# A change to a kernel

A Trainium2 kernel in raw Bass. Each change is traced through the code before it is run; then its result is given, and at the end why.

## The inputs

From the reference program:

~~~python
D_MODEL = 1024
BATCH = 1
SEQ = 512
DEPTH = 2
CHUNK = 64
Q_BLOCK = 128
EPS = 1e-6
ML_HEADS = 4
ML_HD = 256
ML_W = ML_HEADS * ML_HD
ML_CONV = 4
GLA_HEADS = 4
GLA_DK = 64
GLA_DV = 128
GLA_WK = GLA_HEADS * GLA_DK
GLA_W = GLA_HEADS * GLA_DV
GLA_RANK = 16
GLA_TAU = 16.0
DSA_HEADS = 4
DSA_HD = 128
DSA_W = DSA_HEADS * DSA_HD
IDX_HEADS = 8
IDX_DIM = 64
TOPK_MAX = 256
REL_BUCKETS = 32
REL_MAX_DIST = 128
D_MIX = ML_W + GLA_W + DSA_W
COLUMN_LAYOUT = (
    ('ml_q', ML_W), ('ml_k', ML_W), ('ml_v', ML_W), ('ml_o', ML_W), ('ml_z', ML_W),
    ('ml_i', ML_HEADS), ('ml_f', ML_HEADS),
    ('gla_q', GLA_WK), ('gla_k', GLA_WK), ('gla_v', GLA_W), ('gla_a', GLA_RANK), ('gla_r', GLA_W),
    ('dsa_q', DSA_W), ('dsa_k', DSA_W), ('dsa_v', DSA_W), ('dsa_z', DSA_W),
    ('idx_q', IDX_HEADS * IDX_DIM), ('idx_k', IDX_DIM), ('idx_w', IDX_HEADS),
)
N_IN = sum(width for _, width in COLUMN_LAYOUT)
DEPTH_2 = 1
RWKV_HEAD_DIM = 64
DECAY_LORA = 64
N_DIR = 2
def setup_inputs(seed=0):
    out = dict(first_inputs(seed))
    for name, value in second_inputs(seed + 1).items():
        if name != "x":
            out[name + "_2"] = value
    return out
def setup_inputs(seed=0):
    import zlib
    import numpy as np
    out = dict(_drawn_inputs(seed))
    spreads = {}
    factors = {'ml_conv_b': 6.492,
     'ml_b_i': 64.0,
     'ml_norm_g': 3.843,
     'gla_b_a': 8.0,
     'gla_norm_g': 6.122,
     'dsa_q_g': 8.0,
     'dsa_k_g': 8.0,
     'rel_bias': 5.349,
     'rwkv_w2_2': 22.35,
     'rwkv_a2_2': 8.0,
     'rwkv_k_k_2': 16.924,
     'rwkv_k_a_2': 3.056,
     'rwkv_ln_w_2': 15.224,
     'rwkv_ln_b_2': 64.0,
     'da_lq2_2': 3.403,
     'da_lk2_2': 6.97,
     'da_subln_w_2': 12.445,
     'norm_ple_2': 200.0,
     'da_lq1_2': 3.726,
     'da_lk1_2': 3.182,
     'norm_ffn_2': 3.507,
     'rwkv_r_k_2': 3.645}
    for name, (base, spread) in spreads.items():
        noise = np.random.default_rng([zlib.crc32(name.encode()), seed]).standard_normal(out[name].shape)
        drawn = base * np.exp(spread * noise) if base else spread * noise
        out[name] = jnp.asarray(drawn.astype(out[name].dtype))
    for name, factor in factors.items():
        out[name] = (out[name] * factor).astype(out[name].dtype)
    return out
~~~

## The kernel

This version passes the check below. Parts that the changes do not touch are left out, as marked.

~~~python
from contextlib import ExitStack, contextmanager
import math
import concourse.bass as bass
from concourse import mybir
F32 = mybir.dt.float32
F32R = mybir.dt.float32r
ALU = mybir.AluOpType
ACT = mybir.ActivationFunctionType
AX_X = mybir.AxisListType.X
P = 128
S = 512
T = S // P
# ... lines 13 to 15 left out
CHUNK = 64
PER_HEADS = 4
AHEAD_AT = 4
NCH = S // CHUNK
# ... lines 20 to 49 left out
for _n, _w in (("ident", 128), ("ones", 128), ("halves", 128), ("causal", 128), ("chunk_incl_f", 128),
# ... lines 51 to 60 left out
        self.eng, self.sem, self.n = eng, sem, 0
# ... lines 62 to 67 left out
def stage(nc, *names):
    STAGES[0] += 1
    sems = {n: nc.alloc_semaphore(name=f"{n}_{STAGES[0]}") for n in names}
# ... lines 71 to 74 left out
def by_tile(x):
# ... lines 76 to 93 left out
def turns(n):
    for _ in range(n):
        yield
# ... lines 97 to 103 left out
def product_stage(nc, m, weights, units, splits=(), all_first=False, side=None, banks=NB, norm=None, begun=None, begun_split=NSPLIT, ahead=(), late=(), held=(), stores=(), scaled=None, arrive=(), arrivals=None, constants=()):
# ... lines 105 to 113 left out
    bank, before, last_in = [], [], {}
    for u in units:
        for n, _ in enumerate(u["jobs"]):
# ... lines 117 to 131 left out
    side = side or Side([], *[(lambda eng, sem: iter(())) for _ in range(3)])
    loads = norm or ()
    with stage(nc, *side.names, *(arrivals.names if arrivals else ()), "loaded", "xn_ready", "mm_ready", "tile_free", "granule_used", "act_evac", "dve_evac", "dve_own", "high_ready", "low_ready", "x_high", "late", "stored",
# ... lines 135 to 139 left out
        def _(sp):
# ... lines 141 to 167 left out
        def _(pe):
            g = 0
            beside = side.tensor(pe, sem)
            for u, unit in enumerate(units):
                for n in range(unit["granules"]):
# ... lines 173 to 180 left out
                    if unit.get("by_tile"):
# ... lines 182 to 217 left out
            for _ in beside:
                pass
        @block.scalar
        def _(act):
# ... lines 222 to 262 left out
            for _ in beside:
                pass
        @block.gpsimd
        def _(pool):
# ... lines 267 to 276 left out
        def _(dve):
            own = Chain(dve, sem["dve_own"])
            if arrivals:
                for _ in arrivals.vector(dve, sem):
                    pass
            beside = side.vector(dve, sem)
            if scaled:
# ... lines 284 to 298 left out
                for _ in lead:
# ... lines 300 to 314 left out
            for _ in beside:
# ... lines 316 to 349 left out
def head_norms(nc, m, items, width, post, rs, eps=None):
    with stage(nc, "sq_ready", "sum_ready", "log_ready", "rstd_ready", "tile_done", "dve_own") as (block, sem):
        g = len(items[0])
        @block.scalar
        def _(act):
# ... lines 355 to 366 left out
        def _(pe):
# ... lines 368 to 373 left out
        def _(dve):
# ... lines 375 to 379 left out
def norm_side(m, name, items, width, post, squares, rs, bank, starts, ready, order):
    sq, total, log, rstd, own_n = (f"{name}_{n}" for n in ("sq", "sum", "log", "rstd", "own"))
# ... lines 382 to 452 left out
def arrival_sides(m, name, bank, gain, xn, squares):
    done, high, low, sq, added, total, log, rstd = (f"{name}_{n}" for n in ("xn", "high", "low", "sq", "added", "sum", "log", "rstd"))
# ... lines 455 to 503 left out
    nothing = lambda eng, sem: iter(())
    return Side([], nothing, lead_scalar, lead_vector), Side([done, high, low, sq, added, total, log, rstd], tensor, scalar, nothing)
def renormalise_side(m, name, gain, xn, at, inner, jobs):
    done, high, low = (f"{name}_{n}" for n in ("again", "again_high", "again_low"))
# ... lines 508 to 535 left out
def scaled_side(m, name, bank, ends, counts, gain, xn, keep=None, loads=0):
    sq, taken, pair, total, log, rstd, done, high, low = (f"{name}_{n}" for n in ("sq", "taken", "pair", "sum", "log", "rstd", "xn", "high", "low"))
# ... lines 538 to 709 left out
def mlstm_gates(m, bank, jobs_before_qk, dve_base=0):
# ... lines 711 to 757 left out
    def tensor(pe, sem):
# ... lines 759 to 761 left out
        for j in range(T):
            last = pe.matmul(m.ps[:, bank, j * ML_H:(j + 1) * ML_H], u[:, j * P:(j + 1) * P], m.ident[0:ML_H, 0:ML_H],
# ... lines 764 to 783 left out
def mlstm_side(m, after, act_jobs, dve_jobs, flips=0):
# ... lines 785 to 946 left out
def gla_side(m, banks, qkv_jobs, act_jobs):
# ... lines 948 to 954 left out
    def tensor(pe, sem):
# ... lines 956 to 961 left out
        for i in range(2):
            pe.wait_ge(sem["scaled"], 2 * i + 2)
            for t in range(T):
                ins = pe.transpose(AB[i][:, t * P:(t + 1) * P], k[:, i, t * P:(t + 1) * P], m.ident)
            ins.then_inc(sem["gla_tr_ready"], 1)
        def chunk_pair(r):
            for c in range(2 * r, min(2 * r + 2, NCH - 1)):
# ... lines 969 to 982 left out
        def read(c):
            pe.wait_ge(sem["state_ready"], c)
            for h in range(GLA_H):
                up = 64 * (h % 2)
                ins = pe.matmul(o[h][:, c * CHUNK:(c + 1) * CHUNK], state[up:up + 64, c % 4, h // 2, :],
                                q[up:up + 64, h // 2, c * CHUNK:(c + 1) * CHUNK], start=False, stop=(c == NCH - 1))
# ... lines 989 to 1007 left out
        for r in range(1, NCH // 2):
# ... lines 1009 to 1012 left out
        read(NCH - 1)
# ... lines 1014 to 1021 left out
    def vector(dve, sem):
# ... lines 1023 to 1046 left out
        for h in range(GLA_H):
            dve.wait_ge(sem["attn_ready"], h + 1)
            dve.tensor_tensor(by_tile(attn[:, h, :]), by_tile(o[h]), four(m.chunk_incl_f), ALU.mult).then_inc(sem["attn_masked"], 1)
        for r in range(NCH // 2):
            dve.wait_ge(sem["kv_ready"], min(2 * r + 2, NCH - 1))
            for c in range(2 * r, min(2 * r + 2, NCH - 1)):
# ... lines 1053 to 1073 left out
            own.wait()
            dve.tensor_tensor(m.yT[:, 8 + h, :], x, m.yT[:, 8 + h, :], ALU.mult).then_inc(sem["gla_out"], 1)
    def scalar(act, sem):
        own = Chain(act, sem["gla_act"])
        yield
        for i in range(2):
            act.wait_ge(sem["gla_abs_ready"], i + 1)
            own.op(act.activation(ek[:, i, :], ek[:, i, :], ACT.Exp, scale=-1.0))
        own.wait()
        for i in range(2):
            act.activation(ek[:, i, :], ek[:, i, :], ACT.Ln, bias=1.0).then_inc(sem["gla_log_ready"], 1)
        yield
        for i in range(2):
            act.wait_ge(sem["gla_cum_ready"], i + 1)
            act.activation(ek[:, i, :], eq[:, i, :], ACT.Exp, scale=-1.0 / 16).then_inc(sem["gla_exp_ready"], 1)
            act.wait_ge(sem["gla_exp_ready"], 2 * i + 1)
            act.activation(eq[:, i, :], eq[:, i, :], ACT.Exp, scale=1.0 / 16).then_inc(sem["gla_exp_ready"], 1)
        yield
        for i in range(2):
            act.wait_ge(sem["gla_tr_ready"], i + 1)
            act.activation(ktok[:, i, :], AB[i], ACT.Copy).then_inc(sem["copied"], 1)
        yield from turns(6)
        act.wait_ge(sem["read_done"], NCH - 1)
        for h in range(GLA_H):
            act.activation(z[:, h % 2, :] if h < 2 else ek[:, h % 2, :], o[h], ACT.Square).then_inc(sem["gla_sq"], 1)
        yield
        for h in range(GLA_H):
            if h % 2 == 0:
                yield
            act.wait_ge(sem["gla_sum"], h + 1)
            act.activation(m.gla_rs[:, h, :], AB[h % 2], ACT.Ln, bias=m.eps, scale=1.0 / 128).then_inc(sem["gla_log"], 1)
        yield
        act.wait_ge(sem["gla_log"], GLA_H)
        for h in range(GLA_H):
            act.activation(m.gla_rs[:, h, :], m.gla_rs[:, h, :], ACT.Exp, scale=-0.5).then_inc(sem["gla_rstd"], 1)
    return Side(["gla_z_ready", "gla_abs_ready", "gla_log_ready", "gla_cum_ready", "gla_exp_ready", "scaled", "gla_tr_ready", "gla_act", "gla_dve",
                 "copied", "attn_ready", "attn_masked", "kv_ready", "state_ready", "read_done", "gla_sq", "gla_sum",
                 "gla_log", "gla_rstd", "gla_out"], tensor, scalar, vector)
# ... lines 1112 to 1117 stand in the diff
    q, k = m.dsa_q, m.dsa_k
    qg, kg = m.c1("dsa_qg", 1), m.c1("dsa_kg", 1)
    def post(dve, own, i, x, rstd):
        own.op(dve.scalar_tensor_tensor(out=x, in0=x, scalar=(qg if i < DSA_H else kg), in1=rstd, op0=ALU.mult, op1=ALU.mult))
    def ready(act, sem, i):
        act.wait_ge(sem["act_evac"], q_jobs + i + 1)
    return norm_side(m, "qk", [[q[:, h, :]] for h in range(DSA_H)] + [[k[:, h, :]] for h in range(DSA_H)], 128, post,
                     m.rs, m.dsa_norm_rs, bank, [start + n for n in range(2 * DSA_H)],
                     ready, [i for h in range(DSA_H) for i in (h, DSA_H + h)])
def index_side(m, banks, turn_bank, start, base=0, constants_in=0):
    off = m.dsa_off
    steps = [(t, h) for t in range(1, T) for h in range(IDX_H)]
    R = len(banks)
    def tensor(pe, sem):
        yield from turns(2 * start + 1)
        if constants_in:
            pe.wait_ge(sem["late"], 16 * constants_in)
        pe.wait_ge(sem["act_evac"], base + 5)
        for j in range(T):
            ins = pe.matmul(m.ps[:, turn_bank, j * IDX_H:(j + 1) * IDX_H], m.gate_rows[:, j * P:(j + 1) * P],
                            m.ident[32:64, 52:52 + IDX_H], start=True, stop=True)
        ins.then_inc(sem["weights_turned"], 1)
        for n, (t, h) in enumerate(steps):
            lo = 64 * (h % 2)
            if n >= R:
                pe.wait_ge(sem["relu_ready"], n - R + 1)
            pe.matmul(m.ps[:, banks[n % R], 0:(t + 1) * P], m.idx_q[lo:lo + 64, h // 2, t * P:(t + 1) * P],
                      m.idx_k[lo:lo + 64, 0:(t + 1) * P], start=True, stop=True).then_inc(sem["idx_ready"], 1)
            if n % R == R - 1:
                yield from turns(2)
    def scalar(act, sem):
        yield from turns(start)
        for n, (t, h) in enumerate(steps):
            act.wait_ge(sem["idx_ready"], n + 1)
            if n >= 4:
                act.wait_ge(sem["taken"], n - 3)
            act.activation(m.tmp[:, n % 4, 0:(t + 1) * P], m.ps[:, banks[n % R], 0:(t + 1) * P], ACT.Relu).then_inc(sem["relu_ready"], 1)
            if n % R == R - 1:
# ... lines 1156 to 1206 left out
def dsa_side(m, banks):
# ... lines 1208 to 1212 left out
    def tensor(pe, sem):
        yield
        for g in range(N + 4):
# ... lines 1216 to 1224 left out
            if 0 <= n < N:
# ... lines 1226 to 1229 left out
                for j in range(t + 1):
                    ins = pe.transpose(tbank[:, j * P:(j + 1) * P], m.rs[:, n % 2, j * P:(j + 1) * P], m.ident)
# ... lines 1232 to 1320 left out
def rwkv_keys_side(m, banks, base=0):
# ... lines 1322 to 1326 left out
    def vector(dve, sem):
        own = Chain(dve, sem["keys_own"])
        yield from turns(3)
        for d, (sg, a, cum, ex, ex_in, ex_neg) in enumerate(temps):
# ... lines 1331 to 1335 left out
            else:
                total = chunked(cum)[:, :, CHUNK - 1:CHUNK].broadcast_to([P, NCH, CHUNK])
# ... lines 1338 to 1412 left out
    def tensor(pe, sem):
# ... lines 1414 to 1426 left out
        for t in range(T):
            pe.wait_ge(sem["clamped"], t + 1)
            for i in range(4):
                ins = pe.transpose(m.ps[:, banks[t], i * P:(i + 1) * P], v[:, i, t * P:(t + 1) * P], m.ident)
# ... lines 1431 to 1437 left out
def every(mask):
    return mask.rearrange("p (a n) -> p a n", a=1).broadcast_to([P, NCH, CHUNK])
# ... lines 1440 to 1445 left out
class Way:
    def __init__(self, m, d):
        self.d, self.bank = d, 4 * d
        mats = m.rw_mats[:, 8 * d:8 * d + 8, :]
        self.AT, self.BT, self.M, self.MT, self.MbT, self.MkT, _, self.T1 = (mats[:, n, :] for n in range(8))
# ... lines 1451 to 1458 left out
        self.bet_t, self.kha_t = by_tile(mats[:, 6, :]), by_tile(tok[:, 3, :])
# ... lines 1460 to 1474 left out
    def at(self, n):
        return n if self.d == 0 else NCH - 1 - n
# ... lines 1477 to 1496 left out
def rwkv_stage(nc, m, ahead):
    ways = [Way(m, 0), Way(m, 1)]
    ch = chunked
    PER = 4
# ... lines 1501 to 1505 left out
    with stage(nc, "dve_own", "pool_own", "lora_ready", "turn_ready", "sig_ready", "gs_ready", "s_ready", "yi_ready", "yi_taken",
# ... lines 1507 to 1509 left out
        def _(sp):
            for g, (name, value) in enumerate((("pz_ready1", PER), ("yh_ready0", PER), ("yh_ready0", PER))):
# ... lines 1512 to 1516 left out
        def _(pe):
# ... lines 1518 to 1546 left out
            def turned_inverse(w):
                for j in range(T):
                    ins = pe.transpose(bank(w, 3)[:, j * P:(j + 1) * P], w.M[:, j * P:(j + 1) * P], m.ident)
                return ins
            def transposed(w):
                for x in range(NCH):
# ... lines 1553 to 1561 left out
            def turn(i, n):
                w, x = ways[n % 2], n // 2
                for t in range(T):
                    ins = pe.transpose(m.ps[:, 2, t * P:(t + 1) * P], (w.kap_of, w.bet_of, w.kha_of)[x](i)[:, t * P:(t + 1) * P], m.ident)
# ... lines 1566 to 1575 left out
            def walk(i, n):
                if n == 1:
                    pe.wait_ge(sem["gh_taken0"], 2 * i + 2)
                    pe.wait_ge(sem["gh_taken1"], 2 * i + 2)
                else:
                    pe.wait_ge(sem["s_ready"], 12 * i + 2 * (n - 1))
                for w in ways:
                    x = g_place(w.at(n))
                    for hh in range(2):
                        lo = 256 + 128 * (n % 2) + 64 * w.d
                        ins = pe.matmul(m.ps[HALF[hh], 6, lo:lo + 64], w.g[HALF[hh], x:x + 64], w.state(m, n)[HALF[hh], :],
                                        start=True, stop=True)
                ins.then_inc(sem["gs_ready"], 1)
            def walk_out(i):
# ... lines 1590 to 1592 left out
                for n in range(1, NCH):
                    for w in ways:
                        c = w.at(n)
                        for hh in range(2):
                            ins = pe.matmul(m.ps[HALF[hh], 6, c * 64:c * 64 + 64], w.state(m, n)[HALF[hh], :],
                                            w.rho[i % 2][HALF[hh], pair_place(c):pair_place(c) + 64], start=(n == 1 and w.d == 0),
                                            stop=(n == NCH - 1 and w.d == 1))
                ins.then_inc(sem["yi_ready"], 1)
            def beside(i, slot):
                more = i + 1 < PER
# ... lines 1603 to 1622 left out
                if i and 1 <= slot <= 6:
                    walk(i - 1, slot)
# ... lines 1625 to 1643 left out
            for i in range(PER):
                more = i + 1 < PER
# ... lines 1646 to 1678 left out
                    beside(i, 2 * n - 1)
                for w in ways:
                    pe.wait_ge(sem[f"mt_ready{w.d}"], (LAST + 1) * (i + 1))
                    pe.wait_ge(sem[f"bv_copied{w.d}"], i + 1)
                    pe.wait_ge(sem[f"tok_ready{w.d}"], 3 * i + 1)
                    for j in range(T):
                        for h, p in QUADS:
                            x = 2 * j + p
                            ins = pe.matmul(m.ps[HALF[p], w.bank + h, j * P:j * P + P],
                                            w.MT[HALF[h], 64 * x:64 * x + 64], w.cat[HALF[h], x, :], start=True, stop=True)
                    ins.then_inc(sem[f"pz_ready{w.d}"], 1)
                for w in ways:
                    pe.wait_ge(sem[f"pz_copied{w.d}"], i + 1)
                    pe.wait_ge(sem[f"mb_masked{w.d}"], i + 1)
                    pe.wait_ge(sem[f"tok_ready{w.d}"], 3 * i + 2)
                    if w.d == 0:
                        pe.wait_ge(sem["tok_ready1"], 3 * i + 3)
                    elif i:
                        pe.wait_ge(sem["yi_taken"], i)
                    for t in range(T):
                        for p, hh in QUADS:
                            out = m.ps[HALF[hh], w.bank + 2 + p, :].rearrange("q (x n) -> q x n", x=2)[:, :, 64 * turn_of(t):64 * turn_of(t) + 64]
                            ins = pe.matmul(out, w.nPZ[HALF[p], at_slot(hh, t), 0:64], w.MbT_bet(p, hh, t), start=True, stop=True)
                    ins.then_inc(sem[f"rg_ready{w.d}"], 1)
                for w in ways:
                    pe.wait_ge(sem[f"mk_masked{w.d}"], i + 1)
                    pe.wait_ge(sem[f"tok_ready{w.d}"], 3 * i + 3)
                    for t in range(T):
                        values = [m.rw_vtok[HALF[p], t, i * P + 64 * hh:i * P + 64 * hh + 64] for p, hh in QUADS]
                        for (p, hh), v in zip(QUADS, values):
                            pe.matmul(m.ps[HALF[hh], w.bank + p, t * 64:t * 64 + 64], v,
                                      w.MkT[HALF[p], 256 * hh + 64 * turn_of(t):256 * hh + 64 * turn_of(t) + 64], start=True, stop=False)
                        for p, hh in QUADS:
                            pe.matmul(m.ps[HALF[hh], w.bank + p, t * 64:t * 64 + 64], w.nPZ[HALF[p], at_slot(hh, t), 64:P],
                                      w.MbT[HALF[p], 256 * hh + 64 * turn_of(t):256 * hh + 64 * turn_of(t) + 64], start=False, stop=True)
                        for (p, hh), v in zip(QUADS, values):
                            pe.matmul(m.ps[HALF[hh], w.bank + p, 256 + t * 64:320 + t * 64], w.kha_t[HALF[p], t, HALF[hh]], v,
                                      start=True, stop=False)
                        for p, hh in QUADS:
# ... lines 1718 to 1723 stand in the diff
                for w, src in zip(ways, (m.ps[:, 2, :], m.ps[:, 7, :])):
                    act.wait_ge(sem["lora_ready"], 4 * (i - 1) + 2 * x + w.d + 1)
                    act.activation((w.sg, w.a)[x], src, ACT.Sigmoid,
                                   bias=m.c2(("w0", "a0")[x], 8)[:, 4 * w.d + i:4 * w.d + i + 1]).then_inc(sem["sig_ready"], 1)
            def exponentials(i, w):
                act.wait_ge(sem[f"ex_ready{w.d}"], i)
                act.activation(w.ex_in, w.cum, ACT.Exp, scale=-RATE).then_inc(sem[f"exp_ready{w.d}"], 1)
                act.activation(w.ex_neg, w.cum, ACT.Exp, scale=RATE).then_inc(sem[f"exp_ready{w.d}"], 1)
                act.activation(w.sg, w.ex, ACT.Exp, scale=-RATE).then_inc(sem[f"exp_ready{w.d}"], 1)
            def turned(i, n):
                w, x = ways[n % 2], n // 2
                act.wait_ge(sem["turn_ready"], 6 * i + n + 1)
                src = by_tile(m.ps[:, 2, :])
                if x == 0:
                    dst = w.cat[:, :, 0:64].rearrange("p (h t) n -> p h t n", h=2)
                    src = src.rearrange("p t (h n) -> p h t n", h=2)
                else:
                    dst = (w.bet_t, w.kha_t)[x - 1]
                act.activation(dst, src, ACT.Copy).then_inc(sem[f"tok_ready{w.d}"], 1)
            def keyed_values(i, w):
                act.wait_ge(sem[f"bv_ready{w.d}"], i + 1)
                dst = w.cat[:, :, 64:P].rearrange("q (j a) n -> q a j n", a=2)
                src = m.ps[:, w.bank + 2:w.bank + 4, 0:256].rearrange("q a (j n) -> q a j n", n=CHUNK)
                act.activation(dst, src, ACT.Copy).then_inc(sem[f"bv_copied{w.d}"], 1)
            def both_halves(w, dst):
                src = m.ps[:, w.bank + 2:w.bank + 4, :].rearrange("p a (t x n) -> p x (a t) n", x=2, n=CHUNK)
                return act.activation(dst.rearrange("p x (c n) -> p x c n", n=CHUNK), src, ACT.Copy)
            def beside(i, slot):
                more = i + 1 < PER
                if slot in (0, 2, 4, 6, 8):
                    turned(i, slot // 2)
                if slot == 9:
                    turned(i, 5)
                if slot in (1, 3) and more:
                    sigmoids(i + 1, slot // 2)
                if slot in (5, 7):
                    keyed_values(i, ways[(slot - 5) // 2])
                if slot in (7, 8) and more:
                    exponentials(i + 1, ways[slot - 7])
            def ahead_high(part):
                act.wait_ge(sem["ahead0_loaded"], 16)
                act.activation(m.wh[:, AHEAD_AT % NSPLIT, part], m.raw[:, AHEAD_AT % NRAW, part], ACT.Copy).then_inc(sem["high_ready"], 1)
            for i in range(PER):
                for w in ways:
                    act.wait_ge(sem[f"at_ready{w.d}"], i + 1)
                    both_halves(w, w.AT_MbT).then_inc(sem[f"at_copied{w.d}"], 1)
                for w in ways:
                    act.wait_ge(sem[f"bt_ready{w.d}"], i + 1)
                    both_halves(w, w.BT_MkT).then_inc(sem[f"bt_copied{w.d}"], 1)
                for n in range(1, LAST + 1):
                    for w in ways:
                        act.wait_ge(sem[f"xt_ready{w.d}"], (LAST + 1) * i + n)
                        act.activation(w.MT, m.ps[:, w.bank + 3, :], ACT.Copy).then_inc(sem[f"mt_ready{w.d}"], 1)
                    beside(i, 2 * n - 2)
                    beside(i, 2 * n - 1)
                for w in ways:
                    act.wait_ge(sem[f"pz_ready{w.d}"], i + 1)
                    act.activation(w.nPZ, m.ps[:, w.bank:w.bank + 2, :].rearrange("p a (t n) -> p (a t) n", n=P), ACT.Copy,
                                   scale=-1.0).then_inc(sem[f"pz_copied{w.d}"], 1)
                for w in ways:
                    act.wait_ge(sem[f"r_taken{w.d}"], i + 1)
                    if i == 0:
                        act.wait_ge(sem["r_taken1"], 1)
                    if i + 1 < PER:
                        g = w.g.rearrange("q (p n) -> q p n", p=2)
                        act.activation(g, m.ps[:, w.bank + 2:w.bank + 4, 256:S], ACT.Copy).then_inc(sem[f"g_copied{w.d}"], 1)
                y = m.rw_y[:, i, :].rearrange("q (t p n) -> q p t n", p=2, n=64)
                if i + 1 == PER:
                    ahead_high(slice(S, GRAN))
# ... lines 1793 to 1803 stand in the diff
            own = Chain(pool, sem["pool_own"])
            def carried(i):
                eye4 = m.eye64.rearrange("q (c n) -> q c n", c=1).broadcast_to([P, NCH, 64])
                for w in ways:
                    pool.wait_ge(sem[f"g_copied{w.d}"], i + 1)
                    pool.tensor_tensor(ch(w.g), ch(w.g), eye4, ALU.add).then_inc(sem[f"gh_taken{w.d}"], 1)
                for w in ways:
                    el = m.rw_el[:, i % 2, w.d, :].rearrange("q (t p n) -> q p t n", p=2, n=1).broadcast_to([P, 2, T, 64])
                    h = w.h.rearrange("q (p t n) -> q p t n", p=2, n=64)
                    pool.wait_ge(sem[f"h_copied{w.d}"], i + 1)
                    pool.tensor_tensor(h, h, el, ALU.mult).then_inc(sem[f"gh_taken{w.d}"], 1)
            def sums(i, w):
                pool.wait_ge(sem[f"scan_ready{w.d}"], i)
                if w.d == 0:
                    pool.tensor_tensor(w.sg, w.cum, w.sg, ALU.subtract).then_inc(sem["ex_ready0"], 1)
                else:
                    total = ch(w.cum)[:, :, CHUNK - 1:CHUNK].broadcast_to([P, NCH, CHUNK])
                    own.op(pool.tensor_tensor(ch(w.ex), total, ch(w.cum), ALU.subtract))
                    own.wait()
                    pool.tensor_tensor(w.cum, w.ex, w.sg, ALU.add).then_inc(sem["ex_ready1"], 1)
            def rates(i, w):
                kd = m.rw_kds[:, i, :] if w.d == 0 else m.rw_kd1
                pool.wait_ge(sem["sig_ready"], 4 * (i - 1) + 3 + w.d)
                own.op(pool.tensor_scalar(kd, w.a, m.c2("k_a", 4)[:, i:i + 1], m.cols[:, 24 + i:25 + i], ALU.mult, ALU.add))
                own.wait()
                own.op(pool.tensor_tensor(kd, kd, m.rw_u[:, 4 + i, :], ALU.mult))
                pool.tensor_tensor(w.a, w.a, m.rw_kk[:, i, :], ALU.mult).then_inc(sem[f"rate_ready{w.d}"], 1)
            def keys(i, w):
                kd = m.rw_kds[:, i, :] if w.d == 0 else m.rw_kd1
                pool.wait_ge(sem[f"exp_ready{w.d}"], 3 * i)
                pool.wait_ge(sem[f"tok_ready{w.d}"], 3 * i)
                own.wait()
                pool.tensor_tensor(w.kha, kd, w.ex_neg, ALU.mult).then_inc(sem[f"kha_ready{w.d}"], 1)
            pool.wait_ge(sem["rest_ready"], 1)
            for i in range(PER):
                if i:
                    carried(i - 1)
                for w in ways:
                    pool.wait_ge(sem[f"bt_copied{w.d}"], i + 1)
# ... lines 1843 to 1846 left out
                if i + 1 < PER:
# ... lines 1848 to 1860 left out
        def _(dve):
# ... lines 1862 to 1875 left out
            def walk(i, n):
                dve.wait_ge(sem["gs_ready"], 6 * i + n)
                for w in ways:
                    c = w.at(n)
                    lo, x = 256 + 128 * (n % 2) + 64 * w.d, place(c)
                    dve.scalar_tensor_tensor(out=w.state(m, n + 1), in0=m.ps[:, 6, lo:lo + 64], scalar=m.rw_el[:, i % 2, w.d, c:c + 1],
                                             in1=w.h[:, x:x + 64], op0=ALU.mult, op1=ALU.add).then_inc(sem["s_ready"], 1)
# ... lines 1883 to 1887 left out
            def beside(i, slot):
                if i and 1 <= slot <= 6:
                    walk(i - 1, slot)
                if i and slot == 8:
                    walk_out(i - 1)
                if i + 1 < PER and slot in (3, 5):
# ... lines 1894 to 1917 left out
            for i in range(PER):
# ... lines 1919 to 1936 left out
                            dve.wait_ge(sem[f"xt_ready{w.d}"], (LAST + 1) * (i + 1))
                            dve.wait_ge(sem[f"mt_ready{w.d}"], (LAST + 1) * i + n)
                            dve.tensor_tensor(w.MT, w.MT, m.ps[:, w.bank + 3, :], ALU.subtract).then_inc(sem[f"mt_ready{w.d}"], 1)
                    beside(i, 2 * n - 1)
                if i + 1 < PER:
                    for w in ways:
                        keys(i + 1, w)
                for w in ways:
                    to = w.rho[i % 2] if i + 1 < PER else m.rw_last_rho[:, w.d, :]
                    rho, to = (x.rearrange("q (a p n) -> q p a n", p=2, n=P) for x in (w.rho_of(i), to))
                    more = m.ps[:, w.bank + 2:w.bank + 4, 0:256].rearrange("q p (a n) -> q p a n", n=P)
                    dve.wait_ge(sem[f"rg_ready{w.d}"], i + 1)
                    dve.tensor_tensor(to, rho, more, ALU.add).then_inc(sem[f"r_taken{w.d}"], 1)
                    if i + 1 == PER:
                        eye4 = m.eye64.rearrange("q (p t n) -> q p t n", p=1, t=1).broadcast_to([P, 2, T, 64])
                        g = w.g.rearrange("q (p t n) -> q p t n", p=2, n=64)
                        dve.tensor_tensor(g, m.ps[:, w.bank + 2:w.bank + 4, 256:S].rearrange("q p (t n) -> q p t n", n=64), eye4,
                                          ALU.add).then_inc(sem[f"gh_taken{w.d}"], 1)
                y = m.rw_y[:, i, :].rearrange("q (t p n) -> q p t n", p=2, n=64)
                dve.wait_ge(sem["y_taken0"], i + 1)
                if i + 1 == PER:
                    last_h(i, ways[0])
                dve.wait_ge(sem["yh_ready1"], i + 1)
                dve.tensor_tensor(y, y, m.ps[:, 4:6, 0:256].rearrange("q p (t n) -> q p t n", n=64), ALU.add).then_inc(sem["y_taken1"], 1)
                if i + 1 == PER:
                    last_h(i, ways[1])
def rwkv_finish_side(m, bank):
    ways = [Way(m, 0), Way(m, 1)]
    y, last = m.rw_y, PER_HEADS - 1
    work = m.rw_square
    small = m.ps[:, bank + 2, :]
    def tensor(pe, sem):
        def walk(n):
            if n > 1:
                pe.wait_ge(sem["s_ready"], 2 * (n - 1))
            for w in ways:
                x = g_place(w.at(n))
                for hh in range(2):
                    lo = 256 + 128 * (n % 2) + 64 * w.d
# ... lines 1976 to 1984 stand in the diff
        pe.wait_ge(sem["s_ready"], 2 * (NCH - 2))
        for n in range(1, NCH):
            for w in ways:
                c = w.at(n)
                for hh in range(2):
                    ins = pe.matmul(small[HALF[hh], c * 64:c * 64 + 64], w.state(m, n)[HALF[hh], :],
                                    m.rw_last_rho[HALF[hh], w.d, pair_place(c):pair_place(c) + 64], start=(n == 1 and w.d == 0),
                                    stop=(n == NCH - 1 and w.d == 1))
        ins.then_inc(sem["yi_ready"], 1)
        yield
# ... lines 1995 to 2001 stand in the diff
        yield from turns(3)
        for i in range(4):
            pe.wait_ge(sem["rk_ready"], i + 1)
            pe.wait_ge(sem["var_log"], i + 1)
            pe.matmul(m.ps[:, bank + i, :], m.halves, work[:, i, :], start=True, stop=True).then_inc(sem["bonus_ready"], 1)
        yield from turns(2)
        pe.wait_ge(sem["gate_in"], 1)
        for i in range(4):
            pe.wait_ge(sem["bonus_taken"], i + 1)
            pe.matmul(m.ps[:, bank + i, :], m.c2("g2", 512)[:, i * P:(i + 1) * P], m.rw_u[:, 14, :], start=True,
                      stop=True).then_inc(sem["gate_ready"], 1)
    def scalar(act, sem):
        yield
        act.activation(m.rw_u[:, 14, :], m.rw_u[:, 14, :], ACT.Sigmoid).then_inc(sem["gate_in"], 1)
        yield from turns(2)
        for i in range(4):
            act.wait_ge(sem["d_ready"], i + 1)
            act.activation(work[:, i, :], y[:, i, :], ACT.Square).then_inc(sem["y_sq"], 1)
        yield
        for i in range(4):
            act.wait_ge(sem["var_ready"], i + 1)
            act.activation(m.tmp[:, i, :], m.ps[:, bank + i, :], ACT.Ln, scale=1.0 / 64, bias=m.gn_eps).then_inc(sem["var_log"], 1)
        act.wait_ge(sem["var_log"], 4)
        for i in range(4):
            act.activation(m.tmp[:, i, :], m.tmp[:, i, :], ACT.Exp, scale=-0.5).then_inc(sem["y_rstd"], 1)
        yield
    def vector(dve, sem):
# ... lines 2029 to 2038 stand in the diff
                c = w.at(n)
                lo, x = 256 + 128 * (n % 2) + 64 * w.d, place(c)
                dve.scalar_tensor_tensor(out=w.state(m, n + 1), in0=small[:, lo:lo + 64], scalar=m.rw_el[:, last % 2, w.d, c:c + 1],
                                         in1=w.h[:, x:x + 64], op0=ALU.mult, op1=ALU.add).then_inc(sem["s_ready"], 1)
        yield
        yield
        dve.wait_ge(sem["yi_ready"], 1)
        dve.tensor_tensor(y[:, last, :], y[:, last, :], small, ALU.add).then_inc(sem["yi_taken"], 1)
        for i in range(4):
            dve.wait_ge(sem["mean_ready"], i + 1)
            dve.scalar_tensor_tensor(out=y[:, i, :], in0=m.ps[:, bank + i, :], scalar=-1.0 / 64, in1=y[:, i, :],
                                     op0=ALU.mult, op1=ALU.add).then_inc(sem["d_ready"], 1)
        for i in range(4):
            dve.wait_ge(sem["var_ready"], i + 1)
            dve.scalar_tensor_tensor(out=work[:, i, :], in0=m.rw_u[:, i, :], scalar=m.c2("r_k", 4)[:, i:i + 1],
                                     in1=m.rw_kds[:, i, :], op0=ALU.mult, op1=ALU.mult).then_inc(sem["rk_ready"], 1)
        for i in range(4):
            dve.wait_ge(sem["bonus_ready"], i + 1)
            dve.tensor_tensor(m.rw_kds[:, i, :], m.ps[:, bank + i, :], m.rw_u[:, 8 + i, :], ALU.mult).then_inc(sem["bonus_taken"], 1)
        for i in range(4):
            dve.wait_ge(sem["y_rstd"], i + 1)
            own.op(dve.scalar_tensor_tensor(out=y[:, i, :], in0=y[:, i, :], scalar=m.c2("ln_w", 4)[:, i:i + 1], in1=m.tmp[:, i, :],
                                            op0=ALU.mult, op1=ALU.mult))
        dve.wait_ge(sem["bonus_taken"], 4)
        own.wait()
        for i in range(4):
            own.op(dve.scalar_tensor_tensor(out=y[:, i, :], in0=y[:, i, :], scalar=m.c2("ln_b", 4)[:, i:i + 1], in1=m.rw_kds[:, i, :],
                                            op0=ALU.add, op1=ALU.add))
        own.wait()
        for i in range(4):
            dve.wait_ge(sem["gate_ready"], i + 1)
            dve.tensor_tensor(y[:, i, :], y[:, i, :], m.ps[:, bank + i, :], ALU.mult).then_inc(sem["rw_done"], 1)
        yield
    return Side(["gs_ready", "s_ready", "yi_ready", "yi_taken", "mean_ready", "d_ready", "y_sq", "var_ready", "var_log", "y_rstd",
                 "rk_ready", "bonus_ready", "bonus_taken", "gate_in", "gate_ready", "rw_done", "finish_own"], tensor, scalar, lambda dve, sem: iter(())), vector
LAMBDA0 = 0.8 - 0.6 * math.exp(0.0)
ROPE_AT, DIFF_AT = 8, 11
def diff_side(m, banks, qk_jobs):
# ... lines 2077 to 2085 left out
    def tensor(pe, sem):
# ... lines 2087 to 2102 left out
        for g in range(END):
            n = g - 2
            if 0 <= n < N:
# ... lines 2106 to 2108 left out
                for j in range(T):
                    ins = pe.transpose(tbank[:, j * P:(j + 1) * P], m.tmp[:, n % 2, j * P:(j + 1) * P], m.ident)
# ... lines 2111 to 2133 left out
    def scalar(act, sem):
# ... lines 2135 to 2138 left out
        for g in range(END):
# ... lines 2140 to 2148 left out
            if 0 <= n < N:
# ... lines 2150 to 2153 left out
                act.activation(m.probT[:, :, t * P:(t + 1) * P], by_tile(tbank), ACT.Copy).then_inc(sem["tr_copied"], 1)
# ... lines 2155 to 2253 left out
def build(nc, w_first, w_second, small1, small2, consts, rel, xT, pT, vec_scratch, out, tap=None):
    m = Memory()
    STAGES[0] = 0
    with ExitStack() as ctx:
# ... lines 2258 to 2292 left out
        m.ps = ctx.enter_context(nc.psum_tensor("ps", [P, 8, S], F32))
        m.c1 = lambda n, w: small[:, C1[n]:C1[n] + w]
        m.c2 = lambda n, w: small[:, C2[n]:C2[n] + w]
        m.ident, m.ones, m.halves, m.causal = (base[:, n * P:(n + 1) * P] for n in range(4))
# ... lines 2297 to 2371 left out
        def first_products(layer):
            units = features(m.x, lambda i: m.idx_q[:, i, :], 4, copy_to)
            units += [unit(feature_job(m.x, 0, kt=KD, kw=P, act=gates_out), granules=1)]
            for u in units[0:2]:
                u["by_tile"] = True
# ... lines 2377 to 2392 left out
        def second_and_next(layer, begun, after, weights_after, gain, xn, loads, side_after, keep=None, ahead=()):
# ... lines 2394 to 2410 left out
            outs[0]["by_tile"] = True
            outs[0]["needs"] = lambda tile: ("y_low", 1 + max(split_at.index(k) for k in range(tile + 1)))
            outs[1]["after"] = [("gla_out", GLA_H)]
            dsa = [(at - 8 + 2 * k if k < 3 else at + 1, [("o_taken", DSA_H)] + ([("read_done", NCH - 1)] if k == 3 else []), 12 + k) for k in range(4)]
# ... lines 2415 to 2425 left out
            after[0]["by_tile"] = True
# ... lines 2427 to 2460 left out
        begun = len(weights)
        for layer in range(DEPTH - 1):
            units, weights = first_products(layer + 1)
            begun = second_and_next(layer, begun, units, weights, m.c1("norm_g", 8), m.normed, small_in[layer + 1], first_sides,
                                    ahead=second_weights(layer + 1)[:NRAW])
        def w2(first, n):
            return [w_second[i, :, g * GRAN:(g + 1) * GRAN] for i in range(first, first + n) for g in range(2)]
        rwkv_in = [(small[:, 0:8], small2[:, 0:8]), (small[:, 8:N2], small2[:, 8:N2]), (m.rw_masks[:, 0:1088], consts[:, CC["clevel_f"]:CC["clevel_f"] + 1088])]
        xn = arena[:, 20:24, :]
        projections, slots = features(m.x, lambda i: i, 15, lambda i: copy_to(m.rw_u[:, i, :]) if i in (2, 3, 14) else shifted(m, i)), (6, 2, 3, 0, 4, 5, 1, 7)
        second_and_next(DEPTH - 1, begun, [projections[n] for n in slots], [w for n in slots for w in w2(n, 1)], m.c2("norm_mix", 8), xn,
                        rwkv_in, lambda act_base, dve_base: rwkv_keys_side(m, (4, 5, 6, 7), base=dve_base), keep=m.rstd_mix)
        rwkv_stage(nc, m, w2(8, 2))
        rope_in = [(m.rope_cos, consts[:, CC["rope_cos"]:CC["rope_cos"] + S]),
                   (m.rope_sin, consts[:, CC["rope_sin"]:CC["rope_sin"] + S]),
                   (m.rope_perm, consts[:, CC["rope_perm"]:CC["rope_perm"] + P])]
        def gated(f):
            g = m.da_gates[:, f, :]
            return dict(dve=lambda e, ps, own: e.tensor_tensor(g, ps, g, ALU.mult))
        def gated_add(f):
            total, g = m.da_gates[:, f, :], m.da_gates[:, 8 + f, :]
            def go(e, ps, own):
                own.op(e.tensor_tensor(g, ps, g, ALU.mult))
                own.wait()
                own.op(e.tensor_tensor(total, total, g, ALU.add))
                own.wait()
                own.op(e.tensor_copy(m.merged.high(f), total))
                own.wait()
                return e.tensor_tensor(m.merged.low(f), total, m.merged.high(f).bitcast(F32), ALU.subtract)
            return dict(dve=go)
        cols = features(m.x, lambda i: arena[:, i, :], 8, copy_to) + tokens(m.x, m.da_v, 1)
        cols += features(m.x, lambda i: m.da_gates[:, i, :], 16, sigmoid_to)
        branches = []
        for parts, evac, name in ((m.rw_parts, gated, "rw_parts"), (m.da_parts, gated_add, "da_parts")):
            of_branch = [unit(*[feature_job(parts, P * j, **evac(f + j)) for j in range(2)], granules=1) for f in range(0, 8, 2)]
            of_branch[0]["needs"] = lambda tile, name=name: (name, tile + 1)
            branches += of_branch
        outs = features(m.merged, lambda i: m.xT[:, i, :], 8, add_to)
# ... lines 2499 to 2504 stand in the diff
        to_ffn = scaled_side(m, "ffn", 7, [outs_at + 2 * n + 1 for n in range(4)], [gated_jobs - KD + 2 * n + 2 for n in range(4)],
                             m.c2("norm_ffn", 8), arena[:, 38:42, :])
        rstd = m.tmp[:, 1, :]
        def relu2(f):
            h, high, low = m.hid[:, f, :], m.hidden.high(f), m.hidden.low(f)
            def square_in_parts(e, ps, own):
                own.op(e.tensor_tensor(h, h, rstd, ALU.mult))
                own.wait()
                own.op(e.tensor_tensor(high, h, h, ALU.mult))
                own.op(e.tensor_tensor(h, h, h, ALU.mult))
                own.wait()
                return e.tensor_tensor(low, h, high.bitcast(F32), ALU.subtract)
            return dict(act=lambda e, ps: e.activation(h, ps, ACT.Relu), dve=square_in_parts)
        ffn = []
        for half in range(2):
            ups = features(m.x, lambda i: i, 16, relu2)
            downs = [unit(feature_job(m.hidden, 0, kt=8, kw=P, **add_to(m.xT[:, f, :]))) for f in range(KD)]
            downs[0]["needs"] = lambda tile, first=gated_jobs + half * (16 + KD): ("dve_evac", first + tile + 1)
            ffn += ups + downs
        ffn[0]["needs"] = lambda tile: ("ffn_low", tile + 1)
        ffn[0]["by_tile"] = True
        ffn_end, ffn_jobs = start + granules(ffn), gated_jobs + count(ffn, "dve")
        downs_at = ffn_end - 2 * KD
        to_ple = scaled_side(m, "ple", 7, [downs_at + 4 * n + 3 for n in range(4)], [ffn_jobs - KD + 2 * n + 2 for n in range(4)],
                             m.c2("norm_ple", 8), arena[:, 44:48, :])
        to_pp = split_side("pp", [(downs_at + 1, [("late", 80), ("dve_evac", ffn_jobs - KD)], m.p[:, k, :], m.pp.high(k), m.pp.low(k)) for k in range(2)])
        def scaled_to(dst):
            return dict(dve=lambda e, ps, own: e.tensor_tensor(dst, ps, rstd, ALU.mult))
        projected = [unit(*[feature_job(m.pp, P * j, kt=2, kw=512, **copy_to(m.embedding[:, f + j, :])) for j in range(4)], granules=1) for f in (0, 4)]
        projected[0]["needs"] = lambda tile: ("pp_low", tile + 1)
        ple = features(m.x, lambda i: m.gates[:, i, :], 8, scaled_to)
        ple[0]["needs"] = lambda tile: ("ple_low", tile + 1)
        ple[0]["by_tile"] = True
        for u in ffn + projected + ple:
            u["banks"] = 7
        ple_at = ffn_end + granules(projected)
        dst = arena[:, 8:16, :]
        to_out = embed_side(m, 7, [ple_at + 2 * n + 1 for n in range(4)], [ffn_jobs + 2 * n + 2 for n in range(4)],
                            count(mixing + ffn + projected, "act"), m.c2("norm_final", 8), dst)
# ... lines 2544 to 2547 left out
        product_stage(nc, m, w2(8, 22) + w2(30, 8) + w2(46, 8) + w2(38, 8) + w2(54, 8) + w2(66, 1) + w2(62, 4),
                      mixing + ffn + projected + ple, banks=4, late=late, begun=AHEAD_AT, begun_split=1,
# ... lines 2550 to 2562 left out
        both = w[:, lo:lo + 512].reshape(KD, P, 512).transpose(1, 0, 2).reshape(P, 2 * SLOT)
# ... lines 2564 to 2642 left out
def constants():
# ... lines 2644 to 2649 left out
    put("ident", p == x)
# ... lines 2651 to 2697 left out
~~~

## The check

Each version is built for the chip and then run in the instruction-level simulator with its race detector on. The run must end, and the outputs must be finite and agree with the reference within bounds. A version can fail by a data race, a semaphore race, a deadlock, NaN or inf, wrong values, a read of memory that it has not written, or a refusal by the build. The simulator fills memory that was never written with NaN and refuses most reads of bytes that still belong to an earlier tile. The race detector takes semaphore waits and drains, with what follows from them, as order. Queue order serves between TensorE's matmuls and transposes, except in the row-tile case below; on another engine it does not order a compute instruction's write after an earlier compute instruction's read, whatever the distance. It also counts as data races, when nothing orders them, two engines on one PSUM bank and 32-partition quadrant, reads included; two matmuls from different row tiles of one tiling mode into one bank and quadrant; and two Pool instructions in which different Q7 cores both read or both write the same 16 partitions, the cores being counted from each operand's start partition. A wait on an engine's compute instruction covers its earlier compute instructions. Most reads of SBUF or PSUM bytes last written under another tensor's name are refused, padding included.

## Change 1, to the kernel above

~~~diff
--- before.py
+++ after.py
@@ -1112,6 +1112,7 @@
 GONE = -3.0e38
 NEVER = -2.0e38
 DSA_AT, GLA_AT = 12, 32
+BRIDGE = 8
 IDX_AT = 5
 OFF = -1.0e30
 def dsa_norms(m, bank, start, q_jobs):
@@ -1718,6 +1719,9 @@
                             ins = pe.matmul(m.ps[HALF[hh], w.bank + p, 256 + t * 64:320 + t * 64], w.bet_t[HALF[p], t, HALF[hh]],
                                             w.nPZ[HALF[p], at_slot(hh, t), 64:P], start=False, stop=True)
                     ins.then_inc(sem[f"yh_ready{w.d}"], 1)
+            pe.wait_ge(sem["gh_taken0"], 2 * PER - 1)
+            for _ in range(BRIDGE):
+                pe.matmul(m.ps[:, 2, 0:P], m.ident, m.ident, start=True, stop=True)
         @block.scalar
         def _(act):
             def sigmoids(i, x):
@@ -1793,11 +1797,12 @@
                 act.wait_ge(sem["yh_ready0"], i + 1)
                 act.activation(y, m.ps[:, 0:2, 0:256].rearrange("q p (t n) -> q p t n", n=64), ACT.Copy).then_inc(sem["y_taken0"], 1)
                 for w in ways:
-                    if w.d:
+                    if w.d and i + 1 < PER:
                         act.wait_ge(sem["y_taken1"], i + 1)
                     if i + 1 < PER:
                         h = w.h.rearrange("q (p n) -> q p n", p=2)
                         act.activation(h, m.ps[:, w.bank:w.bank + 2, 256:S], ACT.Copy).then_inc(sem[f"h_copied{w.d}"], 1)
+            act.wait_ge(sem["yh_ready1"], PER)
             ahead_high(slice(0, S))
         @block.gpsimd
         def _(pool):
@@ -1976,9 +1981,8 @@
                     ins = pe.matmul(small[HALF[hh], lo:lo + 64], w.g[HALF[hh], x:x + 64], w.state(m, n)[HALF[hh], :],
                                     start=True, stop=True)
             ins.then_inc(sem["gs_ready"], 1)
-        for n in range(1, 3):
-            walk(n)
-        for n in range(3, NCH - 1):
+        walk(1)
+        for n in range(2, NCH - 1):
             yield
             walk(n)
         yield
@@ -1995,7 +1999,7 @@
         pe.wait_ge(sem["yi_taken"], 1)
         for i in range(4):
             pe.matmul(m.ps[:, bank + i, :], m.halves, y[:, i, :], start=True, stop=True).then_inc(sem["mean_ready"], 1)
-        yield from turns(3)
+        yield from turns(2)
         for i in range(4):
             pe.wait_ge(sem["y_sq"], i + 1)
             pe.matmul(m.ps[:, bank + i, :], m.halves, work[:, i, :], start=True, stop=True).then_inc(sem["var_ready"], 1)
@@ -2029,10 +2033,7 @@
         own = Chain(dve, sem["finish_own"])
         for n in range(1, NCH - 1):
             yield
-            if n == 3:
-                yield
-            if n == 5:
-                yield
+            if n > 1:
                 yield
             dve.wait_ge(sem["gs_ready"], n)
             for w in ways:
@@ -2499,6 +2500,7 @@
         outs[0]["needs"] = lambda tile: ("dve_evac", 8 + tile + 1)
         outs[0]["by_tile"] = True
         mixing = cols + branches + outs
+        mixing[0]["by_tile"] = True
         branches_done = sum(len(u["jobs"]) for u in cols + branches)
         start, gated_jobs = granules(mixing), count(mixing, "dve")
         outs_at = start - granules(outs)
~~~

### Trace

**Step 1. The diff, hunk by hunk.**
- `BRIDGE = 8` is a new module constant.
- The `pe` program of `rwkv_stage` gains a wait on `gh_taken0` for 2·4−1 = 7. It then issues eight matmuls of `m.ident` by `m.ident` into `m.ps[:, 2, 0:128]`.
- In the `act` program of `rwkv_stage`, the `y_taken1` wait is dropped at i = 3. A wait on `yh_ready1` for 4 is put before `ahead_high(slice(0, S))`.
- `rwkv_finish_side.tensor` moves `walk(2)` one turn later, and `turns(3)` becomes `turns(2)`.
- `rwkv_finish_side.vector` now takes two yields before every n > 1.
- `mixing[0]` gets `by_tile`.

**Step 2. Can the wait for 7 be met, and only one way?** Pool's `carried(i)` runs for i = 0, 1, 2, since it is called under `if i:`. Each call adds two to `gh_taken0`: one after g, one after h. That gives 6. At i = 3 the DVE adds one with the g sum, `.then_inc(sem[f"gh_taken{w.d}"], 1)`, giving 7. Could the DVE increment arrive before Pool's sixth? PE's `walk(2, 1)` at i = 3 waits for `gh_taken0` ≥ 6, and the `rg_ready0` matmuls of i = 3 are issued after it. The DVE waits for `rg_ready0` ≥ 4 before its g sum. Pool's six therefore come first and 7 means the DVE sum. `last_h` is left out, and it is called only after that sum in the same queue, so it cannot stand in for it.

**Step 3. Who still holds bank 2 when the bridge writes it?** `self.bank = 4 * d`, so way 0 owns banks 0 to 3. At i = 3 the readers of bank 2 are these:
- the DVE rho sum over `w.bank + 2:w.bank + 4`, columns 0:256
- the DVE g sum over columns 256:S
- ACT's `turned(3, n)`, `keyed_values` and `both_halves`

The two DVE reads precede or are the seventh increment. ACT's reads are covered by PE's waits on `tok_ready0` 3i+3, `tok_ready1` 3i+3 and `bv_copied0` i+1. `both_halves` for way 0 comes earlier on ACT than `bv_copied0`, and a wait on an engine's compute instruction covers its earlier compute instructions. ACT's g copy is under `i + 1 < PER` and does not run. The later reads are way 1's rho and g sums in banks 6 and 7, `y` from banks 0:2 and 4:6 and the h parts in columns 256:S of banks w.bank and w.bank+1, so bank 2 is not among them on the printed lines. The body of `last_h` is unseen.

**Step 4. Is the bridge matmul legal?** Stationary and moving are both [128, 128] in SBUF, and the output is 128 fp32 columns, inside one bank. All use all 128 rows. The earlier bank-2 writes from half row tiles (`nPZ[HALF[p], …]`) were consumed before `gh_taken0` reached 7, so they are finished. `start=True` clears the bits of bank 2 only. According to the Trainium skill's PSUM page the clear covers the whole bank, but no group is open there: the `yh` groups lie in `w.bank + p`, which is banks 0, 1, 4 and 5. The result is never read. Later product groups in bank 2 come from the same PE queue.

**Step 5. Does ACT's new wait free what `ahead_high(slice(0, S))` overwrites?** It writes the first half of `m.wh[:, AHEAD_AT % NSPLIT]`. Before, `y_taken1` ≥ 4 implied PE's `yh_ready1` and the DVE's work up to the y sum. Now PE's part is kept by `yh_ready1` ≥ 4. What DVE work loses its cover? ACT at i = 3 still waits for `r_taken0` and `r_taken1` ≥ 4, which cover both rho sums and way 0's g sum. What remains is way 1's g sum, `last_h` of way 0 and the y sum. Their operands are g, h, `rw_el` and `rw_y`, all read by `rwkv_finish_side` in the next stage, so they cannot share bytes with split weights. `eye64` is the one input that this does not cover, and its placement is left out. The `Way` layout lines are also left out, so this remains a modest risk.

**Step 6. Does a removed wait leave another consumer open?** At i = 3 the loop body under `if i + 1 < PER` does nothing, so the dropped `y_taken1` guarded only the last `ahead_high`. For i = 0, 1, 2 the guard on the h copy of way 1 is unchanged.

**Step 7. Semaphore counts in the finish side.** PE: `walk(1)` waits for nothing; `walk(n)` waits for `s_ready` 2(n−1), which is 2, 4, …, 10 for n = 2…6. The read-out waits for 12. The DVE makes two increments for each n = 1…6, so 12 in all. `gs_ready` is waited for as n. Values are unchanged. `walk(n+1)` writes the same bank as the DVE reads, but only after `s_ready` 2n.

**Step 8. Can the new turns deadlock?** PE turns now: walk n at turn n, the read-out at 7, `yi_taken` and means at 8, variance at 10. Before: walks 1 and 2 at turn 1, walk 6 at 5, read-out at 6, means at 7, variance at 10. Everything from the variance on keeps its turn.

DVE turns now: walk n at turn 2n (2, 4, …, 12), and `yi_ready` with the mean waits at 14. Before: 2, 3, 5, 6, 8, 9 and then 11. PE turn t thus needs DVE turn 2(t−1); earlier the pairs were 1→2, 2→3, 3→5, 4→6, 5→8, 6→9, 7→11. If the DVE takes two turns for each PE turn, PE at 8 asks for DVE 14, which is no harder than 7→11. In the other direction the DVE at 14 waits for PE 8, against 11 for PE 7 before, which is looser. The rate itself is in lines left out.

**Step 9. ACT against the later means.** ACT waits for `d_ready` at its turn 4, which now needs PE turn 8 rather than 7. Would PE need a high split that ACT has not made? `index_side` pairs scalar turn start+1 with PE turn 2·start+2, so ACT turn 4 may wait for PE turn 8. ACT turn 5 waits for `var_ready` at PE turn 10, unchanged. The shift fits this ratio exactly.

**Step 10. `by_tile` on `mixing[0]`.** That unit is `cols[0]`, two feature jobs over `m.x`. The flag is used in `first_products` and on `after[0]`, whose units come from the same `features(m.x, …)` builder. The body of the branch at line 181 is left out. Interleaving two accumulation groups by tile is sound where each job has its own bank, which `banks=4` with two jobs allows. Weight granules are still waited for in a branch not printed.

**Step 11. Weighing.** No printed line yields a failure. The riskiest new access is the bridge write to bank 2, closed by `pe.wait_ge(sem["gh_taken0"], 2 * PER - 1)` together with PE's earlier `tok_ready` and `bv_copied` waits. Behind it stand the lost DVE cover over `wh` (a possible race) and the turn rates (a possible deadlock), both dependent on hidden lines while the visible ratios agree. The forecast is a pass.

Verdict before the run: it passes the check (chance of passing: 80 in 100).

### Result

The version passed the check. It also gave the right result on a Trainium2 chip.

## Why change 1 passed

A near version failed with a data race:

~~~text
PsumBankConflict: PSUM bank conflict (core 0): PE WRITE(ps) and the earlier DVE READ(ps) both use PSUM bank 7, partitions 0-31, and nothing orders them: the earlier instruction is DVE instruction #1323 and engine PE is only synchronized with DVE instructions through #1319.
Prior Instruction I-16221 : DVE TensorTensor out=[dt.float32@arena_set+17920:[[25600, 128], [1, 512]]] in=[dt.float32@ps_set+3328:[[4096, 128], [512, 2], [1, 256]], dt.float32@arena_set+7168:[[25600, 128], [0, 2], [0, 4], [1, 64]]] op=AluOpType.add  update:S[gh_taken1_4]++1
[cut]
~~~

From that version to this one:

~~~diff
--- before.py
+++ after.py
@@ -1720,6 +1720,7 @@
                                             w.nPZ[HALF[p], at_slot(hh, t), 64:P], start=False, stop=True)
                     ins.then_inc(sem[f"yh_ready{w.d}"], 1)
+            pe.wait_ge(sem["gh_taken0"], 2 * PER - 1)
             for _ in range(BRIDGE):
-                pe.matmul(m.ps[:, 7, 0:P], m.ident, m.ident, start=True, stop=True)
+                pe.matmul(m.ps[:, 2, 0:P], m.ident, m.ident, start=True, stop=True)
         @block.scalar
         def _(act):
@@ -1984,6 +1985,4 @@
         for n in range(2, NCH - 1):
             yield
-            if n == 2:
-                yield
             walk(n)
         yield
@@ -2001,5 +2000,5 @@
         for i in range(4):
             pe.matmul(m.ps[:, bank + i, :], m.halves, y[:, i, :], start=True, stop=True).then_inc(sem["mean_ready"], 1)
-        yield from turns(3)
+        yield from turns(2)
         for i in range(4):
             pe.wait_ge(sem["y_sq"], i + 1)
@@ -2502,4 +2501,5 @@
         outs[0]["by_tile"] = True
         mixing = cols + branches + outs
+        mixing[0]["by_tile"] = True
         branches_done = sum(len(u["jobs"]) for u in cols + branches)
         start, gated_jobs = granules(mixing), count(mixing, "dve")
~~~

The bridge matmuls could most easily have broken this version. They are the last PE writes of `rwkv_stage`, and nothing reads their result. At i = 3, way 0's bank 2 is still read by the DVE: first its rho sum, then the g sum over columns 256:S of banks 2 and 3. That g sum makes the seventh increment of `gh_taken0`. Pool's six come first, because PE's `walk(2, 1)` waits for 6 before the `rg_ready0` matmuls that the sum needs. So `pe.wait_ge(sem["gh_taken0"], 2 * PER - 1)` puts both reads before the bridge. ACT's reads of bank 2 are covered by PE's waits on `tok_ready0`, `tok_ready1` and `bv_copied0`.

The near version wrote `m.ps[:, 7, 0:P]` with no wait. The message names a DVE add that updates `gh_taken1` and reads `ps_set+3328`, which is 6·512 + 256, so banks 6 and 7. That is way 1's g sum, and PE was ordered only through DVE #1319, not #1323. Columns 0:128 and 256:512 do not overlap, but the rule in the check and on the PSUM page goes by bank and quadrant. Bank 2 removes that pair, and the added wait puts way 0's g sum, which reads bank 2, before the bridge.

In the finish side the counts still match: twelve `s_ready` increments against the read-out's wait for 12.

The trace in hindsight. Steps 2 and 3 decided it: the seventh `gh_taken0` increment is way 0's g sum, and it covers the bank-2 reads.

Step 8 is false in "Before: 2, 3, 5, 6, 8, 9 and then 11". The kept `yield` stood under `if n == 5:`, so n = 5 took three yields, giving 2, 3, 5, 6, 9, 10 and then 12. Its pairs "5→8, 6→9, 7→11" should be 5→9, 6→10, 7→12, and "against 11" should be 12. "Which is looser" is then false too: at two DVE turns for each PE turn, DVE 14 against PE 8 leaves the same slack as DVE 12 against PE 7. The conclusion that PE's wait is no harder than before stands.

Step 5 rested on the left-out placement of `eye64` and body of `last_h`, step 8 on the hidden turn rates, and step 10 on the hidden `by_tile` branch and an unprinted job count. The pass settles these doubts for the simulator.

To carry over. When filler matmuls are added at the end of a stage, list every last reader of the target PSUM bank, whatever its columns, and check that a PE wait covers each one. When the count is shared by two engines, check too that the last increment can only be that reader's.
